# A change to a kernel

A Trainium2 kernel in raw Bass. Each change is traced through the code before it is run; then its result is given, and at the end why.

## The inputs

From the reference program:

~~~python
D_MODEL = 1024
BATCH = 1
SEQ = 256
DEPTH = 2
N_A_LAYERS = DEPTH // 2
N_B_LAYERS = DEPTH - N_A_LAYERS
N_DENSE = (DEPTH + 1) // 2
N_MOE = DEPTH // 2
CONV_K = 31
N_HEADS = 16
HEAD_DIM = D_MODEL // N_HEADS
MOBA_BLOCK = 256
MOBA_TOPK = 3
Q_CHUNK = 32
D_FF = ((8 * D_MODEL // 3 + 255) // 256) * 256
N_EXPERTS = 8
TOP_K_EXPERTS = 2
D_FF_EXPERT = 7 * D_MODEL // 2
ALPHA = (2.0 * DEPTH) ** 0.25
BETA = (8.0 * DEPTH) ** -0.25
LN_EPS = 1e-5
NEG_INF = -1e30
ADA_INIT = 0.5
DEPTH_2 = 1
CHUNK = 64
N_PREV_CHUNKS = 8
BAND = (N_PREV_CHUNKS + 1) * CHUNK
HEAD_DIM_2 = 64
N_HEADS_ATTN = 8
N_HEADS_RWKV = 8
D_ATTN = N_HEADS_ATTN * HEAD_DIM_2
D_RWKV = N_HEADS_RWKV * HEAD_DIM_2
REL_CLIP = 128
DECAY_LORA = 64
AAA_LORA = 64
MV_LORA = 32
GATE_LORA = 160
N_GROUPS = 4
EXPERTS_PER_GROUP = 8
N_EXPERTS_2 = N_GROUPS * EXPERTS_PER_GROUP
TOP_K_IN_GROUP = 2
D_EXPERT = 256
D_PLE = 256
DEEPNORM_ALPHA = (2 * DEPTH_2) ** 0.25
DEEPNORM_BETA = (8 * DEPTH_2) ** -0.25
Q0 = 0
def setup_inputs(seed=0):
    out = dict(first_inputs(seed))
    for name, value in second_inputs(seed + 1).items():
        if name != "x":
            out[name + "_2"] = value
    return out
def setup_inputs(seed=0):
    import zlib
    import numpy as np
    out = dict(_drawn_inputs(seed))
    spreads = {}
    factors = {'ada_b': 3.056,
     'conv_in_b': 4.486,
     'conv_dw_b': 4.397,
     'conv_norm_b': 5.362,
     'conv_out_b': 3.159,
     'kv_ada_b': 4.901,
     'router_b': 2.863,
     'rel_bias_2': 36.92,
     'decay_up_2': 7.658,
     'aaa_base_2': 6.919,
     'k_k_2': 54.183,
     'k_a_2': 8.0,
     'r_k_2': 3.43,
     'gn_g_2': 29.677,
     'gn_b_2': 38.956,
     'router_grp_bias_2': 8.0,
     'router_exp_bias_2': 21.713,
     'w_branch_attn_2': 2.682}
    for name, (base, spread) in spreads.items():
        noise = np.random.default_rng([zlib.crc32(name.encode()), seed]).standard_normal(out[name].shape)
        drawn = base * np.exp(spread * noise) if base else spread * noise
        out[name] = jnp.asarray(drawn.astype(out[name].dtype))
    for name, factor in factors.items():
        out[name] = (out[name] * factor).astype(out[name].dtype)
    return out
~~~

## The kernel

This version passes the check below. Parts that the changes do not touch are left out, as marked.

~~~python
import math
from contextlib import ExitStack
import concourse.bass as bass
from concourse import mybir
F32 = mybir.dt.float32
F32R = mybir.dt.float32r
I32 = mybir.dt.int32
ALU = mybir.AluOpType
ACT = mybir.ActivationFunctionType
AX = mybir.AxisListType.X
P = 128
UNIT = 2048
# ... lines 13 to 18 left out
class Tally:
# ... lines 20 to 23 left out
    def sem(self, name):
        if name not in self.sems:
            self.sems[name] = self.ctx.enter_context(self.nc.semaphore(name.replace(" ", "_")))
        return self.sems[name]
    def mark(self, label, sem, value):
        self.marks[label] = (sem, value)
    def at(self, label):
        if label not in self.marks and not self.known:
            return self.sem("stored"), 1
        sem, value = self.marks.get(label) or self.known[label]
        return self.sem(sem), value
class Engine:
    def __init__(self, tally, eng, name):
        self.t, self.eng, self.name = tally, eng, name
        self.stage = "start"
        self.last = None
    def tick(self, label=None):
        name = f"{self.name} {self.stage}"
        self.t.count[name] = self.t.count.get(name, 0) + 1
        self.last = (name, self.t.count[name])
        if label:
            self.t.mark(label, *self.last)
        return self.t.sem(name)
# ... lines 47 to 60 left out
def col_rows():
    at, n = {}, 0
    for name, rows in (("conv_dw_w", 31), ("conv_dw_b", 1), ("conv_norm_g", 1), ("conv_norm_b", 1),
                       ("conv_out_b", 1), ("conv_in_b", 2), ("ada_b", 12), ("kv_ada_b", 2),
# ... lines 65 to 68 left out
        at[name] = n
        n += rows
    return at, n
def block_pair(nc, A, out, known):
    D, S = 1024, A["x"].shape[1]
    KT, TT = D // P, S // P
# ... lines 75 to 82 left out
    ROW, NROW = col_rows()
    NV = 14
    units = []
    def kmajor(w, c0, cols, kt=KT):
        return w[0:kt * P, c0:c0 + cols].rearrange("(k p) n -> p k n", p=P)
    def add(key, w, c0, cols=256, kt=KT, split=True, r0=0):
        src = w[r0:r0 + kt * P, c0:c0 + cols].rearrange("(k p) n -> p k n", p=P)
        units.append((key, split, kt, cols, src))
    def ada(l, v0, v1):
        for j in range(4 * v0, 4 * v1):
            add(("ada", l, j), A["ada_w"][l], 256 * j, split=False)
    ada(0, 0, 2)
# ... lines 95 to 98 left out
    ada(0, 2, 5)
    for j in range(6):
        add(("ada", 2, j), A["kv_ada_w"], 256 * j, split=False)
    for j in range(4):
        add(("conv_out", j), A["conv_out_w"][0], 256 * j)
    for j in range(6, 8):
        add(("ada", 2, j), A["kv_ada_w"], 256 * j, split=False)
    ada(0, 5, 6)
    w13, w2 = A["ffn_w13"][0], A["ffn_w2"][0]
    late = [("ada", 1, j) for j in range(24)]
    def down(j):
        add(("ffn2", j), w2, 0, D, 2, r0=256 * j)
        for _ in range(3):
            if late:
                key = late.pop(0)
                add(key, A["ada_w"][1], 256 * key[2], split=False)
    for j in range(NP):
        add(("ffn a", j), w13, 256 * j)
        add(("ffn b", j), w13, FF + 256 * j)
# ... lines 118 to 177 left out
    at_unit = {u[0]: n for n, u in enumerate(units)}
# ... lines 179 to 181 left out
    with ExitStack() as ctx:
        T = Tally(nc, ctx, known)
# ... lines 184 to 188 left out
        bank = [ctx.enter_context(nc.psum_tensor(f"bank{i}", [P, 512], F32)) for i in range(8)]
        xT = sb("xT", [P, KT, S])
        arena = nc.sbuf_base
        Hh, Hl = sb("Hh", [P, KT, S], F32R), sb("Hl", [P, KT, S], F32R)
# ... lines 193 to 199 left out
        cols = sb("cols", [P, KT, NROW])
        mods = sb("mods", [P, NV, KT])
# ... lines 202 to 212 left out
        FOLDS = {"ffnin": (0, 0, 4, 3), "kv": (1, 2, 1, 0), "q": (1, 1, 1, 0), "m1": (2, 1, 4, 3)}
# ... lines 214 to 219 left out
        before = sb("before", [P, P])
# ... lines 221 to 246 left out
        def weights(n):
            key, split, kt, c, _ = units[n]
# ... lines 249 to 255 left out
        def take(pe, job, group="A"):
            i = T.rot.get(group, 0)
            T.rot[group] = i + 1
            b = GROUPS[group][i % len(GROUPS[group])]
            if T.occupant.get(b):
                pe.eng.wait_ge(*T.at("ev " + T.occupant[b]))
            T.occupant[b] = job
            T.banks[job] = b
            return bank[b]
        def ps(job):
            return bank[T.known.get("bank", {}).get(job, 0)]
        VEC = lambda l, v: 6 * l + v
        def mod(l, v, kt):
            return mods[:, VEC(l, v), kt:kt + 1]
# ... lines 270 to 277 left out
        def col(name, kt, i=0):
            r = ROW[name] + i
            return cols[:, kt, r:r + 1]
# ... lines 281 to 309 left out
        at_pair = {p: n for n, p in enumerate(pairs)}
        def ada_row(pair):
            r = 2 + 2 * (at_pair[pair] % 3)
            return scr[:, r:r + 2, :].rearrange("p k t -> p (k t)")
        nxt = {"act": 0, "dve": 0}
        def split_hi(act, upto):
            while nxt["act"] <= min(upto, len(units) - 1):
                n = nxt["act"]
                if units[n][4] is None:
                    break
                nxt["act"] += 1
                key, split, kt, c, _ = units[n]
                if not split:
                    continue
                i = split_before[n]
                landed(act, n)
                if i >= SPLIT:
                    act.eng.wait_ge(T.sem("unit_done"), after_split(i - SPLIT) + 1)
                nc.scalar.activation(ring_hi[:, i % SPLIT, 0:kt * c], ring_raw[:, n % RAW, 0:kt * c],
                                     ACT.Copy).then_inc(T.sem("hi_done"), 1)
        def split_lo(dve, upto):
            while nxt["dve"] <= min(upto, len(units) - 1):
                n = nxt["dve"]
                if units[n][4] is None:
                    break
                nxt["dve"] += 1
                key, split, kt, c, _ = units[n]
                if not split:
                    continue
                i = split_before[n]
                landed(dve, n)
                dve.eng.wait_ge(T.sem("hi_done"), i + 1)
                if i >= SPLIT:
                    dve.eng.wait_ge(T.sem("unit_done"), after_split(i - SPLIT) + 1)
                nc.vector.tensor_tensor(ring_lo[:, i % SPLIT, 0:kt * c], ring_raw[:, n % RAW, 0:kt * c],
                                        ring_hi[:, i % SPLIT, 0:kt * c].bitcast(F32),
                                        ALU.subtract).then_inc(T.sem("lo_done"), 1)
        split_units = [n for n, u in enumerate(units) if u[1]]
        after_split = lambda i: split_units[i]
        def attention(pe, name, heads, Q, K, V):
            mm = nc.tensor.matmul
            bank_o = {}
            for i in range(heads + 3):
                if i < heads:
                    h = i
                    b = take(pe, f"{name} s {h}")
                    k, r = h // 2, slice(64 * (h % 2), 64 * (h % 2) + 64)
# ... lines 357 to 360 left out
                if 2 <= i < heads + 2:
                    h = i - 2
                    b = take(pe, f"{name} pT {h}", "B")
# ... lines 364 to 368 left out
                if i >= 3:
                    h = i - 3
                    k, r = h // 2, slice(64 * (h % 2), 64 * (h % 2) + 64)
                    if h % 2 == 0:
                        bank_o[k] = take(pe, f"{name} o {k}", "C")
# ... lines 374 to 376 left out
                    hs = slice(64 * h, 64 * h + 64)
# ... lines 378 to 381 left out
        def rwkv_pe(pe):
            mm = nc.tensor.matmul
            pe.stage = "rwkv"
            def job(name, body, waits=()):
                b = take(pe, name)
# ... lines 387 to 415 left out
            for a in range(TT):
                cs = slice(a * P, (a + 1) * P)
# ... lines 418 to 420 left out
                for q in range(2):
                    r = slice(64 * q, 64 * q + 64)
# ... lines 423 to 462 left out
                ys = take(pe, f"ys {a}", "C")
                for cc in range(2):
                    c = 2 * a + cc
                    b0 = slice(64 * cc, 64 * cc + 64)
                    t64 = slice(a * P + 64 * cc, a * P + 64 * cc + 64)
# ... lines 468 to 479 left out
                    def state(b, i):
                        ks = slice(i * P, (i + 1) * P)
                        mm(b[:, ks], ktok[b0, ks], Vtok[b0, a, ks], start=True, stop=False)
                        return mm(b[:, ks], btok[b0, ks], U[b0, ks], start=False, stop=True)
                    if c < 3:
                        job(f"S {c}", each(4, state))
                yu = take(pe, f"yu {a}", "B")
                pe.eng.wait_ge(*T.at(f"Ark {a} 1"))
                pe.eng.wait_ge(*T.at(f"Arb {a} 1"))
                for h in range(HEADS2):
                    o = yu[64 * (h % 2):64 * (h % 2) + 64, (h // 2) * P:(h // 2 + 1) * P]
                    hs = slice(64 * h, 64 * h + 64)
# ... lines 492 to 498 left out
        def rwkv_act(act):
# ... lines 500 to 535 left out
            for a in range(TT):
# ... lines 537 to 563 left out
                for cc in range(2):
                    c = 2 * a + cc
                    b0 = slice(64 * cc, 64 * cc + 64)
# ... lines 567 to 582 left out
        def rwkv_dve(dve):
# ... lines 584 to 587 left out
            for j in range(2):
                s = slice(2 * j, 2 * j + 2)
# ... lines 590 to 595 left out
            for k in range(4):
                for c in range(4):
                    cs = slice(64 * c, 64 * c + 64)
# ... lines 599 to 632 left out
            for j in range(2):
                s = slice(2 * j, 2 * j + 2)
# ... lines 635 to 641 left out
            for a in range(TT):
                for q in range(2):
# ... lines 644 to 660 left out
                    late = ["mm yu 0"] if a else []
                    masked(f"Arb {n}", by_head(ArbT), m_iu, late)
# ... lines 663 to 669 left out
                    for o, mk in enumerate((m_o32, m_o64)):
# ... lines 671 to 673 left out
                for cc in range(2):
                    c = 2 * a + cc
                    b0 = slice(64 * cc, 64 * cc + 64)
# ... lines 677 to 725 left out
        def tok_parts(m, j):
# ... lines 727 to 731 left out
            h, q = 512 * (j // 2), slice(64 * (j % 2), 64 * (j % 2) + 64)
# ... lines 733 to 737 left out
        def moe_pe(pe, m, H):
# ... lines 739 to 742 left out
            b = take(pe, nm + " logits")
# ... lines 744 to 750 left out
            for j in range(4):
                b = take(pe, f"{nm} tok {j}")
# ... lines 753 to 757 left out
            b = take(pe, nm + " count", "B")
# ... lines 759 to 772 left out
            for i, (hf, part, kk) in enumerate(gather_order):
# ... lines 774 to 810 left out
            def turn(n):
# ... lines 812 to 817 left out
                last.then_inc(pe.tick(f"mm {nm} turn {n}"), 1)
            def down(n):
# ... lines 820 to 826 left out
                for h in range(2):
                    i = m.unit(n, 4 + h)
                    wh, wl = (w.rearrange("p (k n) -> p k n", n=D) for w in halves(i))
                    for c in range(2):
                        o, ns = bank[DOWN + c][:, :], slice(512 * c, 512 * c + 512)
# ... lines 832 to 860 left out
            def scatter(g, blocks):
                for kk in blocks:
                    o = bank[end_bank[kk // 2]][:, (kk % 2) * S:(kk % 2 + 1) * S]
                    for part, y in enumerate((xg_hi, xg_lo)):
# ... lines 865 to 868 left out
            for n in range(m.N):
# ... lines 870 to 872 left out
                if n:
                    turn(n - 1)
# ... lines 875 to 893 left out
            turn(m.N - 1)
# ... lines 895 to 901 left out
        def moe_act(act, m):
# ... lines 903 to 918 left out
            def turned(n):
                eng.wait_ge(*T.at(f"mm {nm} turn {n}"))
# ... lines 921 to 933 left out
            for j in range(4):
                act.eng.wait_ge(*T.at(f"mm {nm} tok {j}"))
                dst, _, src = tok_parts(m, j)
# ... lines 937 to 946 left out
            for i, (hf, part, kk) in enumerate(gather_order):
# ... lines 948 to 982 left out
            split_hi(act, nxt["act"] + 1)
        def moe_dve(dve, m):
# ... lines 985 to 1069 left out
            for hf in range(2):
                cs = slice(512 * hf, 512 * hf + 512)
# ... lines 1072 to 1084 left out
            for i, (hf, which, kk) in enumerate(gather_order):
# ... lines 1086 to 1127 left out
            def hidden(n):
                eng.wait_ge(*T.at(f"{nm} silu {n}"))
                eng.wait_ge(*T.at(f"{nm} up {n} 3"))
                if n >= 2:
                    eng.wait_ge(*T.at(f"mm {nm} turn {n - 2}"))
                g, src = n // m.per, bank[value_bank(n)]
                w = 512 if m.G == 1 else 256
                for e in range(512 // w):
                    cs = slice(e * w, (e + 1) * w)
# ... lines 1137 to 1176 left out
            split_lo(dve, nxt["dve"] + 1)
# ... lines 1178 to 1187 left out
        def rest_sp(sp, m, w_gate, w_up, w_down):
            eng, R = sp.eng, lambda what: T.sem(f"{m.name}_rest_{what}")
            per, total = rest_chunks(eng, m)
            with when_full(sp, m):
                with eng.Fori(0, m.E) as e:
                    with eng.Fori(0, per) as c:
                        n = e * per + c
                        eng.wait_ge(R("dve"), n * 7 + 1)
                        for h in range(2):
                            eng.dma_start(rest_w[:, 4 * h:4 * h + 4, :], w_gate(e, slice(512 * h, 512 * h + 512), c))\
                               .then_inc(R("load"), 16)
                        eng.wait_ge(R("pe"), n * 4 + 2)
                        for h in range(2):
                            eng.dma_start(rest_w[:, 4 * h:4 * h + 4, :], w_up(e, slice(512 * h, 512 * h + 512), c))\
# ... lines 1202 to 1277 left out
        for j in range(8, 20):
            conv_order.append(("ada", j))
            for _ in range(8):
# ... lines 1281 to 1296 left out
        def conv_pool(pool):
            pool.eng.wait_ge(*T.at("ev cols 1"))
            for n, (k, i) in enumerate(pe_taps):
# ... lines 1300 to 1305 left out
        def conv_act(act, row_out):
            for what, which in conv_order:
                if what == "ada" and which % 2:
                    row_out(0, which // 2)
# ... lines 1310 to 1337 left out
        def softmax_rest(dve, name, heads, bias, lo, hi):
            tt, ts, stt = nc.vector.tensor_tensor, nc.vector.tensor_scalar, nc.vector.scalar_tensor_tensor
            dve.eng.wait_ge(*T.at("alibi"))
            for i in range(heads + 5):
                if i < heads:
# ... lines 1343 to 1355 left out
                    for m, (c0, w) in enumerate(((0, P), (P, 2 * P))):
                        nc.vector.tensor_reduce(sm[:, m:m + 1], pr[:, h % 3, c0:c0 + w], AX, ALU.max,
                                                         negate=True).then_inc(dve.tick(f"{name} max {h}"), 1)
                if 1 <= i < heads + 1:
# ... lines 1360 to 1364 left out
                    for m, (c0, w) in enumerate(((0, P), (P, 2 * P))):
# ... lines 1366 to 1374 left out
        def _(eng):
# ... lines 1376 to 1383 left out
            sources = [
# ... lines 1385 to 1388 left out
                ("ada_b", A["ada_b"].rearrange("a (r d) -> (a r) d", d=D), 12, D),
                ("kv_ada_b", A["kv_ada_b"].rearrange("(r d) -> r d", d=D), 2, D),
# ... lines 1391 to 1398 left out
            for name, src, n, width in sources:
                r = ROW[name]
                small_load("rows landed", rows[r:r + n, 0:width], src)
            r = ROW["tok_mix_2"] + 1
# ... lines 1403 to 1405 left out
            for name in ("decay_base_2", "aaa_base_2", "k_k_2", "k_a_2", "gn_g_2", "gn_b_2"):
                r = ROW[name]
                small_load("rows landed", rows[r:r + 1, 0:512], A[name])
            r = ROW["r_k_2"]
# ... lines 1410 to 1432 left out
            def spread():
                sp.eng.wait_ge(*T.at("m1 done"))
                sp.eng.wait_ge(*T.at("rel ready"))
                for h in range(HEADS2):
                    row = rel[h:h + 1, :]
                    src = bass.AP(row.tensor, row.offset + P - 1, [list(row.ap[0]), [-1, P], [1, S]])
# ... lines 1439 to 1446 left out
            for n, (key, split, kt, c, src) in enumerate(units):
# ... lines 1448 to 1492 left out
        def _(eng):
# ... lines 1494 to 1563 left out
        def _(eng):
# ... lines 1565 to 1576 left out
            def columns(key, job, Xh, Xl, fresh=None):
                n = at_unit[key]
                kt, c = units[n][2], units[n][3]
                jobs = [job] if c <= 2 * P else [f"{job}.{i}" for i in range(c // (2 * P))]
                banks = [take(pe, i) for i in jobs]
                ready(n)
                wh, wl = weights(n)
                for blk in range(c // P):
                    o = banks[blk // 2][:, (blk % 2) * S:(blk % 2 + 1) * S]
                    for k in range(kt):
# ... lines 1587 to 1589 left out
                        cs = slice(blk * P, (blk + 1) * P)
# ... lines 1591 to 1596 left out
            def rows_of(key, job, Xh, Xl):
                n = at_unit[key]
                b = take(pe, job)
# ... lines 1600 to 1602 left out
                for t in range(TT):
                    o = b[:, t * c:(t + 1) * c]
                    ts = slice(t * P, (t + 1) * P)
# ... lines 1606 to 1611 left out
            def adaptive(l, j, turned):
                n = at_unit[("ada", l, j)]
                if j % 2 == 0:
                    take(pe, f"ada {l} {j // 2}")
                b = bank[T.banks[f"ada {l} {j // 2}"]]
                ready(n)
                w, _ = weights(n)
# ... lines 1619 to 1622 left out
                unit_end(last, n, f"ada {l} {j // 2}" if j % 2 else None)
                if j % 2:
                    to_turn.append((l, j // 2))
                    if turned and len(to_turn) > 1:
                        turn_row(turned)
            def turn_row(turned):
                l, p = to_turn.pop(0)
                o = turned(l, p)
                pe.eng.wait_ge(*T.at(f"row {l} {p}"))
                for i in range(4):
                    last = mm(o[:, i:i + 1], ada_row((l, p))[:, i * P:(i + 1) * P], ones[:, 0:1],
                              start=True, stop=True)
                last.then_inc(pe.tick(f"mm turn {l} {p}"), 1)
            def transposes(job, pairs, group="A"):
                b = take(pe, job, group)
# ... lines 1638 to 1640 left out
            def ln_stats(name, z):
                b = take(pe, "ln " + name)
# ... lines 1643 to 1647 left out
                b = take(pe, "lv " + name)
# ... lines 1649 to 1655 left out
            for j in range(2):
                transposes(f"cols {j}", [(k, rows[:, (4 * j + k) * P:(4 * j + k + 1) * P]) for k in range(4)])
            pe.eng.wait_ge(*T.at("x landed"))
            x_in = tB[:, :, :].rearrange("p (a k) t -> p a (k t)", a=TT)
            for j in range(4):
                transposes(f"x {j}", [(2 * k + a, x_in[:, a, (2 * j + k) * P:(2 * j + k + 1) * P])
                                      for k in range(2) for a in range(TT)])
            pe.stage = "conv"
            pe.eng.wait_ge(*T.at("ccol"))
            pe.eng.wait_ge(*T.at("routing constants"))
            b = take(pe, "turn first", "B")
            first = lambda l, p: b[:, 4 * p:4 * p + 4]
            for j in range(8):
                adaptive(0, j, first)
            turn_row(first)
            pe.eng.wait_ge(*T.at("Hh conv"))
            pe.eng.wait_ge(*T.at("Hl conv"))
            for j in range(4):
                columns(("conv a", j), f"conv a {j}", Hh, Hl)
                columns(("conv g", j), f"conv g {j}", Hh, Hl)
            b2 = take(pe, "turn rest", "B")
            rest = lambda l, p: b2[:, 4 * (p - 4):4 * (p - 4) + 4]
            for what, which in conv_order:
                if what == "ada":
                    adaptive(0, which, rest)
                    continue
                k, i = which
                if i == 0:
                    dw = take(pe, f"dw {k}", "C")
                    pe.eng.wait_ge(*T.at(f"ev conv a {k // 2}"))
                pe.eng.wait_ge(*T.at(f"diag {k} {i}"))
                last = mm(dw[:, 0:S], diag[k, i], uT[:, k, i:i + S], start=(i == 0), stop=(i == TAPS - 1))
                if i == TAPS - 1:
                    last.then_inc(pe.tick(f"mm dw {k}"), 1)
            turn_row(rest)
            ln_stats("conv", tA)
            for j in range(6):
                adaptive(2, j, None)
            pe.eng.wait_ge(*T.at("Gh conv"))
            pe.eng.wait_ge(*T.at("Gl conv"))
            for j in range(4):
# ... lines 1697 to 1710 stand in the diff
            def turned(l, p):
                if p % 2 == 0:
                    take(pe, f"turn {l} {p // 2}")
                return bank[T.banks[f"turn {l} {p // 2}"]][:, 4 * (p % 2):4 * (p % 2) + 4]
            def ffn_down(j):
                n = at_unit[("ffn2", j)]
                pe.eng.wait_ge(*T.at(f"fh {j}"))
                pe.eng.wait_ge(*T.at(f"fl {j}"))
                ready(n)
                wh, wl = weights(n)
                for cb in range(KT):
                    cs = slice(cb * P, (cb + 1) * P)
                    o = acc[cb // 2][:, (cb % 2) * S:(cb % 2 + 1) * S]
                    for k in range(2):
                        g = 2 * (j % 4) + k
                        first = j == 0 and cb % 2 == 0 and k == 0
                        end = j == NP - 1 and k == 1
                        mm(o, wh[:, k, cs], Gh[:, g, :], start=first, stop=False, skip_group_check=True)
                        mm(o, wh[:, k, cs], Gl[:, g, :], start=False, stop=False, skip_group_check=True)
                        last = mm(o, wl[:, k, cs], Gh[:, g, :], start=False, stop=end, skip_group_check=True)
                unit_end(last, n)
                T.mark(f"ffn down {j}", "unit_done", n + 1)
                for _ in range(3):
                    if late:
                        adaptive(1, late.pop(0), turned)
                        if not late:
                            turn_row(turned)
# ... lines 1738 to 1743 stand in the diff
            ln_stats("ln1", tA)
            pe.stage = "attn"
            for j in range(4):
                columns(("k", j), f"k {j}", Hh, Hl, None if j else "kv")
            for j in range(4):
                rows_of(("v", j), f"v {j}", Hh, Hl)
            pe.eng.wait_ge(*T.at("Gh q"))
            pe.eng.wait_ge(*T.at("Gl q"))
            for j in range(4):
                columns(("q", j), f"q {j}", Gh, Gl)
            attention(pe, "a1", HEADS, tD, tB, tC[:, :, :].rearrange("p (a k) t -> p a (k t)", a=TT))
            pe.eng.wait_ge(*T.at("Hh wo"))
            pe.eng.wait_ge(*T.at("Hl wo"))
            for j in range(4):
                columns(("wo", j), f"wo {j}", Hh, Hl)
            ln_stats("ln2", tA)
            pe.stage = "m1"
            moe_pe(pe, m1, tD)
            rest_pe(pe, m1, tD)
            ln_stats("ln3", tA)
            pe.stage = "b2"
            ln_stats("ln4", tA)
            for j in range(8):
                columns(("rw", j), f"rw {j}", Hh, Hl, None if j else "b2")
            for j in range(2):
                rows_of(("v2", j), f"v2 {j}", Hh, Hl)
            for key in ("q2", "k2"):
                for j in range(2):
                    columns((key, j), f"{key} {j}", Hh, Hl)
            for j in range(4):
                columns(("ga", j), f"ga {j}", Hh, Hl)
            attention(pe, "a2", HEADS2, Q2, K2, V2)
            pe.eng.wait_ge(*T.at("Gh b2"))
            pe.eng.wait_ge(*T.at("Gl b2"))
            for j in range(2):
                columns(("wa", j), f"wa {j}", Gh[:, 0:4, :], Gh[:, 4:8, :])
            rwkv_pe(pe)
            for j in range(4):
                columns(("gb", j), f"gb {j}", Hh, Hl)
# ... lines 1783 to 1786 left out
            pe.eng.wait_ge(*T.at("Hh mix"))
            pe.eng.wait_ge(*T.at("Hl mix"))
            for j in range(4):
                columns(("w_out", j), f"w_out {j}", Hh, Hl)
# ... lines 1791 to 1795 left out
            pe.stage = "ple"
            pe.eng.wait_ge(*T.at("p landed"))
            transposes("pT", [(2 * k + a, p_in[:, a, k * P:(k + 1) * P]) for k in range(2) for a in range(TT)])
            for j in range(4):
                columns(("pg", j), f"pg {j}", Hh, Hl, None if j else "ple")
            pe.eng.wait_ge(*T.at("Gh ple"))
            pe.eng.wait_ge(*T.at("Gl ple"))
            columns(("pp", 0), "pp", Gh[:, 0:2, :], Gl[:, 0:2, :])
            ln_stats("ln7", tA)
            for a in range(TT):
                for j in range(2):
                    for k in range(4):
                        pe.eng.wait_ge(*T.at(f"f out {4 * j + k}"))
                    transposes(f"out {a} {j}", [(k, tD[:, 4 * j + k, a * P:(a + 1) * P]) for k in range(4)])
        @block.scalar
        def _(eng):
            act = Engine(T, eng, "act")
            run = nc.scalar.activation
            def halves_hi(name, dst, src):
                for j in range(4):
                    act.eng.wait_ge(*T.at(f"f {name} {j}"))
                    run(dst[:, 2 * j:2 * j + 2, :], src[:, 2 * j:2 * j + 2, :], ACT.Copy).then_inc(act.tick(f"hi {name} {j}"), 1)
            def ln(name):
                for h in range(4):
                    act.eng.wait_ge(*T.at(f"centred {name} {h}"))
                    run(tC[:, 2 * h:2 * h + 2, :], tA[:, 2 * h:2 * h + 2, :], ACT.Square)\
                        .then_inc(act.tick(f"square {name} {h}"), 1)
                act.eng.wait_ge(*T.at("eps"))
                run(warm[:, :], eps[:, 0:1], ACT.Sqrt)
                act.eng.wait_ge(*T.at(f"mm var {name}"))
                act.eng.wait_ge(*T.at("eps"))
                run(stat[:, 0, :], ps("lv " + name)[:, 0:S], ACT.Sqrt, bias=eps[:, 0:1]).then_inc(act.tick(f"ev lv {name}"), 1)
                T.mark(f"std {name}", *act.last)
            def affine_hi(name, of, dst):
                for k in range(KT):
                    act.eng.wait_ge(*T.at(f"normed {of} {k // 2}"))
                    g, b = affine_of(name, k)
                    run(dst[:, k, :], tA[:, k, :], ACT.Identity, scale=g, bias=b).then_inc(act.tick(f"hi {name} {k}"), 1)
            def affine_odd(name, of, dst, label):
                for k in range(1, KT, 2):
# ... lines 1836 to 1843 stand in the diff
                    act.eng.wait_ge(*T.at("mm turn %d %d" % pairs[n - 3]))
                run(ada_row((l, p)), ps(f"ada {l} {p}")[:, :], ACT.Copy).then_inc(act.tick(f"ev ada {l} {p}"), 1)
                T.mark(f"row {l} {p}", *act.last)
            split_hi(act, 0)
            for j in range(2):
                act.eng.wait_ge(*T.at(f"mm cols {j}"))
                run(cols[:, 4 * j:4 * j + 4, :],
                             ps(f"cols {j}")[:, :].rearrange("p (k r) -> p k r", r=P)[:, :, 0:NROW], ACT.Copy).then_inc(act.tick(f"ev cols {j}"), 1)
            act.eng.wait_ge(*act.own())
            act.eng.wait_ge(*T.at("c padded"))
            run(cpad[:, :, 0], cols[:, :, ROW["c"]], ACT.Silu).then_inc(act.tick("ccol"), 1)
            for j in range(4):
                act.eng.wait_ge(*T.at(f"mm x {j}"))
                run(xT[:, 2 * j:2 * j + 2, :], ps(f"x {j}")[:, :].rearrange("p (k t) -> p k t", k=2),
                             ACT.Copy).then_inc(act.tick(f"ev x {j}"), 1)
            act.stage = "conv"
            for p in range(4):
                row_out(0, p)
            halves_hi("conv", Hh, tD)
            T.mark("Hh conv", *act.last)
            for j in range(4):
                split_hi(act, at_unit[("conv g", j)] + 2)
                act.eng.wait_ge(*T.at(f"mm conv g {j}"))
                for b in range(2):
                    k = 2 * j + b
                    run(tC[:, k, :], ps(f"conv g {j}")[:, b * S:(b + 1) * S], ACT.Sigmoid,
                                 bias=col("conv_in_b", k, 1)).then_inc(act.tick(f"ev conv g {j}"), 1)
# ... lines 1871 to 1876 stand in the diff
                    run(tD[:, k, :], tA[:, k, :], ACT.Silu, bias=col("conv_norm_b", k),
                                 scale=col("conv_norm_g", k)).then_inc(act.tick(), 1)
                T.mark(f"f convo {j}", *act.last)
                act.eng.wait_ge(*act.own())
# ... lines 1881 to 1887 stand in the diff
                    act.eng.wait_ge(*T.at(f"mm {job} {j}"))
                    act.eng.wait_ge(*T.at(f"mods {l} {v}"))
                    for b in range(2):
                        k = 2 * j + b
                        run(tB[:, k, :], ps(f"{job} {j}")[:, b * S:(b + 1) * S], ACT.Identity,
                                     scale=mod(l, v, k), bias=gb[:, k:k + 1] if bias else 0.0).then_inc(act.tick(f"ev {job} {j}"), 1)
                    T.mark(f"gated {job} {j}", *act.last)
# ... lines 1895 to 1903 stand in the diff
                if j < NP:
                    split_hi(act, at_unit[("ffn b", j)] + 2)
                    act.eng.wait_ge(*T.at(f"mm ffn a {j}"))
                    if j >= 4:
                        act.eng.wait_ge(*T.at(f"fh {j - 4}"))
                        act.eng.wait_ge(*T.at(f"fl {j - 4}"))
                    run(tB[:, 2 * (j % 4):2 * (j % 4) + 2, :],
                                 ps(f"ffn a {j}")[:, :].rearrange("p (k t) -> p k t", k=2), ACT.Silu).then_inc(act.tick(f"ev ffn a {j}"), 1)
                    act.eng.wait_ge(*T.at(f"f ffn {j}"))
                    if j >= 4:
                        act.eng.wait_ge(*T.at(f"ffn down {j - 4}"))
                    g = 2 * (j % 4)
                    run(Gh[:, g:g + 2, :], tC[:, g:g + 2, :], ACT.Copy).then_inc(act.tick(f"fh {j}"), 1)
                if j:
                    for _ in range(3):
                        if late:
                            i = late.pop(0)
                            if i % 2:
                                row_out(1, i // 2)
            split_hi(act, at_unit[("ffn2", NP - 1)] + 3)
            for i in range(4):
                act.eng.wait_ge(*T.at(f"ffn down {NP - 1}"))
                act.eng.wait_ge(*T.at("mods 0 5"))
                for b in range(2):
                    k = 2 * i + b
                    run(tB[:, k, :], ps(f"ffn acc {i}")[:, b * S:(b + 1) * S], ACT.Identity,
                                 scale=mod(0, 5, k)).then_inc(act.tick(f"ev ffn acc {i}"), 1)
                T.mark(f"gated ffn {i}", *act.last)
            ln("ln1")
            act.stage = "attn"
            affine_hi("kv", "ln1", Hh)
            affine_hi("q", "ln1", Gh)
            T.mark("Gh q", *act.last)
            for j in range(4):
                split_hi(act, at_unit[("k", j)] + 2)
                act.eng.wait_ge(*T.at(f"mm k {j}"))
                if j == 0:
                    act.eng.wait_ge(*T.at("Gl q"))
                run(tB[:, 2 * j:2 * j + 2, :], ps(f"k {j}")[:, :].rearrange("p (k t) -> p k t", k=2),
# ... lines 1943 to 1945 left out
            for j in range(4):
                split_hi(act, at_unit[("v", j)] + 2)
# ... lines 1948 to 1951 left out
            for j in range(4):
                split_hi(act, at_unit[("q", j)] + 2)
# ... lines 1954 to 1957 left out
            softmax_exp(act, "a1", HEADS, Hh)
            T.mark("Hh wo", *act.last)
# ... lines 1960 to 1972 left out
            affine_hi("b2", "ln4", Hh)
            for j in range(8):
                split_hi(act, at_unit[("rw", j)] + 2)
# ... lines 1976 to 1982 left out
            for j in range(2):
                split_hi(act, at_unit[("v2", j)] + 2)
# ... lines 1985 to 1987 left out
            for key, dst, sc in (("q2", Q2, 0.125), ("k2", K2, 1.0)):
                for j in range(2):
                    split_hi(act, at_unit[(key, j)] + 2)
# ... lines 1991 to 1994 left out
            for j in range(4):
                split_hi(act, at_unit[("ga", j)] + 2)
# ... lines 1997 to 2002 left out
            split_hi(act, at_unit[("wa", 1)] + 2)
            rwkv_act(act)
            act.stage = "b2 end"
            for j in range(4):
                split_hi(act, at_unit[("gb", j)] + 2)
# ... lines 2008 to 2012 left out
            split_hi(act, at_unit[("wb", 1)] + 2)
            halves_hi("mix", Hh, tC)
            T.mark("Hh mix", *act.last)
            for j in range(4):
                split_hi(act, at_unit[("w_out", j)] + 2)
# ... lines 2018 to 2024 left out
            affine_hi("ple", "ln6", Hh)
            act.eng.wait_ge(*T.at("mm pT"))
            run(Gh[:, 0:2, :], ps("pT")[:, :].rearrange("p (k t) -> p k t", k=2), ACT.Copy).then_inc(act.tick("Gh ple"), 1)
            for j in range(4):
                split_hi(act, at_unit[("pg", j)] + 2)
# ... lines 2030 to 2042 left out
        def _(eng):
            dve = Engine(T, eng, "dve")
            tt, ts, stt = nc.vector.tensor_tensor, nc.vector.tensor_scalar, nc.vector.scalar_tensor_tensor
            def halves_lo(name, dst, src, hi):
                for j in range(4):
                    s = slice(2 * j, 2 * j + 2)
                    dve.eng.wait_ge(*T.at(f"hi {name} {j}"))
                    tt(dst[:, s, :], src[:, s, :], hi[:, s, :].bitcast(F32), ALU.subtract).then_inc(dve.tick(), 1)
            def affine_lo(name, f, dst, hi):
                for j in range(4):
# ... lines 2053 to 2055 left out
                    s = slice(2 * j, 2 * j + 2)
# ... lines 2057 to 2063 left out
            def fold_in(name):
                i, l, vs, vb = FOLDS[name]
                g, b = cols[:, :, ROW["ln_g"] + i], cols[:, :, ROW["ln_b"] + i]
                o = fold[:, list(FOLDS).index(name), :, :]
                dve.eng.wait_ge(*T.at(f"mods {l} {vs}"))
                dve.eng.wait_ge(*T.at(f"mods {l} {vb}"))
                tt(o[:, 0, :], g, mods[:, VEC(l, vs), :], ALU.mult).then_inc(dve.tick(), 1)
                tt(o[:, 1, :], b, mods[:, VEC(l, vs), :], ALU.mult).then_inc(dve.tick(), 1)
                dve.eng.wait_ge(*dve.own())
                tt(o[:, 1, :], o[:, 1, :], mods[:, VEC(l, vb), :], ALU.add).then_inc(dve.tick(f"fold {name}"), 1)
            def modulate(name, l, vs, vb, dst):
                dve.eng.wait_ge(*T.at(f"mods {l} {vs}"))
                dve.eng.wait_ge(*T.at(f"mods {l} {vb}"))
# ... lines 2077 to 2079 left out
            def ln(name):
                b = ps("ln " + name)
                dve.eng.wait_ge(*T.at(f"mm mean {name}"))
                for h in range(4):
                    s = slice(2 * h, 2 * h + 2)
                    tt(tA[:, s, :], tA[:, s, :], b[:, 0:S].unsqueeze(1).to_broadcast([P, 2, S]), ALU.subtract)\
                        .then_inc(dve.tick(f"centred {name} {h}"), 1)
                T.mark("ev ln " + name, *dve.last)
                dve.eng.wait_ge(*T.at(f"std {name}"))
                nc.vector.reciprocal(stat[:, 1, :], stat[:, 0, :]).then_inc(dve.tick(), 1)
                dve.eng.wait_ge(*dve.own())
                for h in range(4):
                    s = slice(2 * h, 2 * h + 2)
                    dve.eng.wait_ge(*T.at(f"square {name} {h}"))
                    tt(tA[:, s, :], tA[:, s, :], stat[:, 1, :].unsqueeze(1).to_broadcast([P, 2, S]),
                                ALU.mult).then_inc(dve.tick(f"normed {name} {h}"), 1)
                dve.eng.wait_ge(*dve.own())
            def affine(g, b, i):
                dve.eng.wait_ge(*dve.own())
                for k in range(KT):
                    ts(xT[:, k, :], tA[:, k, :], col(g, k, i), col(b, k, i), ALU.mult, ALU.add).then_inc(dve.tick(), 1)
                T.mark(f"x {g} {i}", *dve.last)
                dve.eng.wait_ge(*dve.own())
            def residual(name, job, key, l=None):
                for j in range(4):
                    if key:
                        split_lo(dve, at_unit[(key, j)] + 2)
                    dve.eng.wait_ge(*T.at(f"gated {job} {j}"))
                    for k in (2 * j, 2 * j + 1):
                        stt(tA[:, k, :], xT[:, k, :], ALPHA, tB[:, k, :], ALU.mult, ALU.add).then_inc(dve.tick(f"z {name} {k}"), 1)
            split_lo(dve, 0)
            dve.eng.wait_ge(*T.at("ev cols 1"))
            for l in range(2):
                for v in (1, 2, 4, 5):
                    c = cols[:, :, ROW["ada_b"] + VEC(l, v)]
                    nc.vector.tensor_scalar(c, c, 1.0, None, ALU.add).then_inc(dve.tick(), 1)
            c = cols[:, :, ROW["kv_ada_b"] + 1]
            nc.vector.tensor_scalar(c, c, 1.0, None, ALU.add).then_inc(dve.tick("bias"), 1)
            dve.stage = "conv"
            def biased(job, vectors):
                for i, (l, v) in enumerate(vectors):
                    dve.eng.wait_ge(*T.at(f"mm turn {l} {2 * v + 1}"))
                for i, (l, v) in enumerate(vectors):
                    row = ROW["ada_b"] + VEC(l, v) if l < 2 else ROW["kv_ada_b"] + v
                    tt(mods[:, VEC(l, v), :], ps(job)[:, 8 * i:8 * i + 8], cols[:, :, row], ALU.add)\
# ... lines 2125 to 2130 stand in the diff
                dve.eng.wait_ge(*T.at(f"ev x {j}"))
            modulate("conv", 0, 1, 0, tD)
            halves_lo("conv", Hl, tD, Hh)
            T.mark("Hl conv", *dve.last)
            done = {}
            for j in range(4):
                split_lo(dve, at_unit[("conv g", j)] + 2)
                dve.eng.wait_ge(*T.at(f"mm conv a {j}"))
                dve.eng.wait_ge(*T.at(f"gate {j}"))
                dve.eng.wait_ge(*T.at("u padded"))
                for b in range(2):
                    k = 2 * j + b
                    stt(uT[:, k, PAD:PAD + S], ps(f"conv a {j}")[:, b * S:(b + 1) * S],
                                 col("conv_in_b", k), tC[:, k, :], ALU.add, ALU.mult).then_inc(dve.tick(f"ev conv a {j}"), 1)
                dve.eng.wait_ge(*dve.own())
                if j < 3:
                    conv_dve(dve, range(0, 2), done, 10)
            conv_dve(dve, range(0, 2), done)
# ... lines 2149 to 2168 stand in the diff
                    dve.eng.wait_ge(*T.at(f"ev ffn a {j}"))
                    if j >= 4:
                        dve.eng.wait_ge(*T.at(f"fh {j - 4}"))
                        dve.eng.wait_ge(*T.at(f"ffn down {j - 4}"))
                    g = 2 * (j % 4)
                    tt(tC[:, g:g + 2, :], tB[:, g:g + 2, :],
                                ps(f"ffn b {j}")[:, :].rearrange("p (k t) -> p k t", k=2), ALU.mult).then_inc(dve.tick(f"ev ffn b {j}"), 1)
                    T.mark(f"f ffn {j}", *dve.last)
                    dve.eng.wait_ge(*T.at(f"fh {j}"))
                    tt(Gl[:, g:g + 2, :], tC[:, g:g + 2, :], Gh[:, g:g + 2, :].bitcast(F32),
                                ALU.subtract).then_inc(dve.tick(f"fl {j}"), 1)
                if j:
                    for _ in range(3):
                        if late:
                            i = late.pop(0)
                            if i == 23 or (i >= 5 and i % 4 == 1):
                                split_lo(dve, at_unit[("ada", 1, i)] + 2)
                                v = 5 if i == 23 else (i - 5) // 4
                                biased(f"turn 1 {v}", [(1, v)])
            split_lo(dve, at_unit[("ffn2", NP - 1)] + 3)
            for name in ("kv", "q", "m1"):
                fold_in(name)
            residual("ln1", "ffn", None)
            ln("ln1")
            dve.stage = "attn"
            affine_lo("kv", tD, Hl, Hh)
            T.mark("Hl kv", *dve.last)
            affine_lo("q", tB, Gl, Gh)
            T.mark("Gl q", *dve.last)
            affine("ln_g", "ln_b", 1)
            for key in ("k", "v", "q"):
                for j in range(4):
                    split_lo(dve, at_unit[(key, j)] + (2 if key == "q" and j == 3 else 2))
            softmax_rest(dve, "a1", HEADS, lambda h, c0, w: (alibi[:, c0:c0 + w], 2.0 ** (-8.0 * (h + 1) / HEADS)), Hl, Hh)
            T.mark("Hl wo", *dve.last)
            T.mark("a1 done", *dve.last)
            residual("ln2", "wo", "wo")
            ln("ln2")
            dve.stage = "m1"
# ... lines 2208 to 2218 left out
            affine_lo("b2", xT, Hl, Hh)
# ... lines 2220 to 2223 left out
            for j in range(8):
                split_lo(dve, at_unit[("rw", j)] + 2)
# ... lines 2226 to 2238 left out
            for key, n in (("v2", 2), ("q2", 2), ("k2", 2), ("ga", 4)):
                for j in range(n):
                    split_lo(dve, at_unit[(key, j)] + 2)
# ... lines 2242 to 2248 left out
            split_lo(dve, at_unit[("wa", 1)] + 2)
# ... lines 2250 to 2258 left out
            for j in range(4):
                split_lo(dve, at_unit[("gb", j)] + 2)
            dve.eng.wait_ge(*T.at("gate b"))
            for j in range(2):
                split_lo(dve, at_unit[("wb", j)] + 2)
# ... lines 2264 to 2270 left out
            halves_lo("mix", Hl, tC, Hh)
            T.mark("Hl mix", *dve.last)
            for j in range(4):
                split_lo(dve, at_unit[("w_out", j)] + 2)
# ... lines 2275 to 2289 left out
            affine_lo("ple", xT, Hl, Hh)
# ... lines 2291 to 2295 left out
            for j in range(4):
                split_lo(dve, at_unit[("pg", j)] + 2)
            for j in range(4):
                dve.eng.wait_ge(*T.at(f"gate p {j}"))
                dve.eng.wait_ge(*T.at(f"mm pp.{j}"))
                s = slice(2 * j, 2 * j + 2)
# ... lines 2302 to 2309 left out
_INS = ["x", "c", "ada_w", "ada_b", "ln_g", "ln_b", "conv_in_w", "conv_in_b", "conv_dw_w", "conv_dw_b",
        "conv_norm_g", "conv_norm_b", "conv_out_w", "conv_out_b", "kv_ada_w", "kv_ada_b", "w_kv", "w_q", "w_o",
# ... lines 2312 to 2316 left out
def kernel(**inputs):
# ... lines 2318 to 2329 left out
    _, known = program({})
    nc, _ = program(known)
    r = _run(nc, [arrays], core_ids=[0])
    return r.results[0]["out_0"]
~~~

## The check

Each version is built for the chip and then run in the instruction-level simulator with its race detector on. The run must end, and the outputs must be finite and agree with the reference within bounds. A version can fail by a data race, a semaphore race, a deadlock, NaN or inf, wrong values, a read of memory that it has not written, or a refusal by the build. The simulator fills memory that was never written with NaN and refuses most reads of bytes that still belong to an earlier tile.

## Change 1, to the kernel above

~~~diff
--- before.py
+++ after.py
@@ -1697,14 +1697,12 @@
                 columns(("conv_out", j), f"out0 {j}", Gh, Gl)
                 if j == 0:
                     b3 = take(pe, "turn kv", "B")
-                    kv = lambda l, p: b3[:, 4 * (p if l else 4 + p - 10):][:, 0:4]
+                    kv = lambda l, p: b3[:, 4 * p:4 * p + 4]
                     for _ in range(3):
                         turn_row(kv)
             ln_stats("ln0", tA)
             for l, j in [(2, 6), (2, 7)] + [(0, j) for j in range(20, 24)]:
                 adaptive(l, j, None)
-            for _ in range(3):
-                turn_row(kv)
             pe.stage = "ffn"
             acc = [take(pe, f"ffn acc {i}", "D") for i in range(4)]
             late = list(range(24))
@@ -1738,6 +1736,10 @@
             for j in range(NP):
                 columns(("ffn a", j), f"ffn a {j}", Hh, Hl, None if j else "ffnin")
                 columns(("ffn b", j), f"ffn b {j}", Hh, Hl)
+                if j == 0:
+                    b4 = take(pe, "turn late")
+                    for i in range(3):
+                        turn_row(lambda l, p: b4[:, 4 * i:4 * i + 4])
                 if j:
                     ffn_down(j - 1)
             ffn_down(NP - 1)
@@ -1836,8 +1838,8 @@
                     act.eng.wait_ge(*T.at(f"normed {of} {k // 2}"))
                     g, b = affine_of(name, k)
                     run(dst[:, k, :], tA[:, k, :], ACT.Identity, scale=g, bias=b).then_inc(act.tick(f"{label} {k}"), 1)
-            def row_out(l, p):
-                split_hi(act, at_unit[("ada", l, 2 * p + 1)] + 2)
+            def row_out(l, p, ahead=2):
+                split_hi(act, at_unit[("ada", l, 2 * p + 1)] + ahead)
                 act.eng.wait_ge(*T.at(f"mm ada {l} {p}"))
                 n = at_pair[(l, p)]
                 if n >= 3:
@@ -1871,6 +1873,7 @@
                 T.mark(f"gate {j}", *act.last)
             conv_act(act, row_out)
             ln("conv")
+            split_hi(act, at_unit[("conv_out", 0)])
             for j in range(4):
                 act.eng.wait_ge(*T.at(f"normed conv {j}"))
                 for k in (2 * j, 2 * j + 1):
@@ -1881,7 +1884,7 @@
                 run(Gh[:, 2 * j:2 * j + 2, :], tD[:, 2 * j:2 * j + 2, :], ACT.Copy).then_inc(act.tick(f"hi convo {j}"), 1)
             T.mark("Gh conv", *act.last)
             for p in range(3):
-                row_out(2, p)
+                row_out(2, p, 0)
             def gated(l, v, key, job, bias=None):
                 for j in range(4):
                     split_hi(act, at_unit[(key, j)] + 2)
@@ -1895,9 +1898,10 @@
             act.eng.wait_ge(*T.at("gb"))
             gated(0, 2, "conv_out", "out0", True)
             ln("ln0")
+            split_hi(act, at_unit[("ffn a", 0)])
+            affine_hi("ffnin", "ln0", Hh)
             for l, p in ((2, 3), (0, 10), (0, 11)):
-                row_out(l, p)
-            affine_hi("ffnin", "ln0", Hh)
+                row_out(l, p, 0)
             act.stage = "ffn"
             late = list(range(24))
             for j in range(NP + 1):
@@ -2125,6 +2129,13 @@
                         .then_inc(dve.tick("ev " + job), 1)
                 for l, v in vectors:
                     T.mark(f"mods {l} {v}", *dve.last)
+            def biased_half(job, i, l, p):
+                v, ks = p // 2, slice(4 * (p % 2), 4 * (p % 2) + 4)
+                row = ROW["ada_b"] + VEC(l, v) if l < 2 else ROW["kv_ada_b"] + v
+                dve.eng.wait_ge(*T.at(f"mm turn {l} {p}"))
+                tt(mods[:, VEC(l, v), ks], ps(job)[:, 4 * i:4 * i + 4], cols[:, ks, row], ALU.add)\
+                    .then_inc(dve.tick("ev " + job), 1)
+                T.mark(f"mods {l} {v}", *dve.last)
             dve.eng.wait_ge(*T.at("bias"))
             biased("turn first", [(0, 0), (0, 1)])
             for j in range(4):
@@ -2149,20 +2160,26 @@
             conv_dve(dve, range(2, KT - PE_BLOCKS), done)
             biased("turn rest", [(0, v) for v in range(2, 5)])
             ln("conv")
+            split_lo(dve, at_unit[("conv_out", 0)])
             halves_lo("convo", Gl, tD, Gh)
             T.mark("Gl conv", *dve.last)
             dve.eng.wait_ge(*T.at("mods 0 2"))
             tt(gb[:, :], cols[:, :, ROW["conv_out_b"]], mods[:, VEC(0, 2), :], ALU.mult).then_inc(dve.tick("gb"), 1)
             fold_in("ffnin")
+            for p in range(3):
+                biased_half("turn kv", p, 2, p)
             residual("ln0", "out0", "conv_out")
             ln("ln0")
+            split_lo(dve, at_unit[("ffn a", 0)])
             affine_lo("ffnin", tD, Hl, Hh)
             T.mark("Hl ffn", *dve.last)
             affine("ln_g", "ln_b", 0)
-            biased("turn kv", [(2, 0), (2, 1), (0, 5)])
             dve.stage = "ffn"
             late = list(range(24))
             for j in range(NP + 1):
+                if j == 1:
+                    for i, pair in enumerate(((2, 3), (0, 10), (0, 11))):
+                        biased_half("turn late", i, *pair)
                 if j < NP:
                     split_lo(dve, at_unit[("ffn b", j)] + 2)
                     dve.eng.wait_ge(*T.at(f"mm ffn b {j}"))
~~~

### Trace

1. Hunks, in order.
 - PE conv_out: `kv` becomes `b3[:, 4 * p:4 * p + 4]`, and three later `turn_row(kv)` calls leave.
 - PE ffn: at j == 0 a group-A bank `turn late` is taken and three `turn_row` calls fill columns 0:12.
 - ACT `row_out` gains `ahead=2`.
 - ACT gains `split_hi` up to `conv_out 0` after `ln("conv")`; `row_out(2, p, 0)` for p = 0..2.
 - ACT gains `split_hi` up to `ffn a 0`; `affine_hi("ffnin")` moves ahead of the rows (2,3), (0,10), (0,11).
 - DVE gains `biased_half`, which adds four columns of `mods` from one PSUM piece.
 - DVE gains two `split_lo` calls, three `biased_half("turn kv", ...)` before `residual("ln0")`, and three `biased_half("turn late", ...)` at j == 1. `biased("turn kv", ...)` leaves.

2. `kv` indices. `adaptive(2, j, None)` for j = 0..5 appends (2,0), (2,1), (2,2) to `to_turn`. The three pops write b3[:, 0:4], [4:8], [8:12]. DVE passes i = p, so it reads 0:4, 4:8, 8:12. The layout matches, and [P,4] bank columns, `mods[:, VEC, ks]` and `cols[:, ks, row]` agree in shape. One PSUM input and one SBUF input are legal for VectorE.

3. `turn late`. After `ln_stats("ln0")`, `to_turn` receives (2,3), (0,10), (0,11). `ffn_down`, which appends the l = 1 pairs, first runs at j = 1, so the three pops at j = 0 take exactly these. The lambda captures `i`, but `turned(l, p)` is called inside the same iteration, giving 0:4, 4:8, 8:12. DVE enumerates the same pairs with i = 0..2. Indices close.

4. Size of group A. The `GROUPS` line is left out. `columns(("pp", 0), "pp", ...)` takes `pp.0`..`pp.3` before any matmul, so A needs four banks. The ffn accumulators hold four D banks through the loop while A takes continue, so A is disjoint from D. With eight banks, A has four.

5. Could the early splits deadlock? `conv_out 0` must land, and its load depends on earlier units leaving the raw ring (RAW is left out). PE takes `ln conv`, `lv conv`, `ada 2 0`, `ada 2 1`, `ada 2 2` in A. The last reuses the `ln conv` bank, whose eviction is `T.mark("ev ln " + name, *dve.last)`, before ACT can finish `ln("conv")`. The first two reuse the banks of earlier conv rows, which `conv_act` has evicted. PE can therefore finish the six ada units without anything beyond the ACT split.
 On DVE, `biased_half` waits for turns that follow `columns(("conv_out", 0), ...)`. That unit needs its low half, which the added `split_lo(dve, at_unit[("conv_out", 0)])` now issues earlier. No cycle.

6. The same question for `ffn a 0`. PE's `ada 2 3`, `ada 0 10`, `ada 0 11` reuse the banks of `out0 2`, `out0 3` and `ln ln0`. All three are evicted independently of the new ACT split. Then `ffn a 0` reuses `lv ln0`, `ffn b 0` reuses `ada 2 3`, and `turn late` reuses `ada 0 10`; both of the latter are freed by `row_out`, which waits for no ffn matmul. `row 2 3` is made before ACT enters its ffn loop, so PE's wait inside `turn_row` can be met.

7. Bank `turn late` is next reused by `ada 1 1`, taken in `ffn_down(1)` at j = 2. DVE evicts it at the start of its j = 1 trip. `T.at("ev turn late")` comes from the known marks and is the value of the third `biased_half`. Closed.

8. Row slots in `scr`. The `pairs` list is left out; if it follows unit order, `row_out(2, 3, 0)` waits `mm turn 2 0`, and `row_out(1, 0)` waits `mm turn 2 3`, now issued after `ffn b 0`. Neither needs a later ACT instruction. The removed +2 look-ahead is made up by the `split_hi` calls in `gated` and in the ffn loop.

9. Marks. `mods 2 0` ends at p = 1, `mods 2 1` at (2,3), `mods 0 5` at (0,11). `fold_in("kv")` and `fold_in("q")` run after the ffn loop; ACT's scale by mod(0, 5) waits `mods 0 5`. No reader precedes its half. `gb` and `fold_in("ffnin")` use vectors from `turn rest`.

10. PSUM sharing of b3. The old `biased` first ran `for i, (l, v) in enumerate(vectors): dve.eng.wait_ge(...)` over all vectors, and only then read the bank. The new helper has one wait, `dve.eng.wait_ge(*T.at(f"mm turn {l} {p}"))`, followed at once by `tt(..., ps(job)[:, 4 * i:4 * i + 4], ...)`. For p = 0 that admits the read after four matmuls of (2,0).
 What is PE doing then? Its next call is `turn_row(kv)` for (2,1), which waits only `row 2 1` from ACT and writes b3[:, 4:8] over all 128 partitions. Nothing makes PE wait for `ev turn kv` between the turns; `take` ran once, before them.

11. Does different-column access excuse it? The Trainium skill's PSUM page says a collision is by bank and 32-partition quadrant, disjoint columns included, and that TensorE writes against VectorE reads must be guarded by bank. Both accesses cover all four quadrants of b3. The p = 1 read against the (2,2) matmuls has the same gap.

12. Could another chain order them? ACT's rows (2,0)..(2,2) all precede `gb`'s wait on ACT and owe nothing to `biased_half`. DVE's waits before p = 0 include `hi convo`, `hi_done` and earlier mods, and none of them is on these turns. No line orders DVE's p = 0 read with PE's (2,1) writes.
 The timing is also close. PE needs `Gl conv` from DVE and then 48 matmuls of `out0 0`, so DVE, after a few tiny operations, is probably already sitting at `mm turn 2 0` when it fires. PE continues with (2,1) at that moment.

13. `turn late` has the same form. At j = 1 DVE waits `mm turn 2 3` and reads columns 0:4 while (0,10) may be written to the same bank. DVE's earlier `mm ffn b 0` wait is before all three turns, so it orders nothing here. It is less likely to overlap in time, since DVE first does the ffn 0 products.

14. Weighing. Indices, splits, bank rotation and marks close on the printed lines. The fault met first is the unguarded read of b3 by VectorE beside TensorE's next turn, a PSUM bank conflict that no semaphore orders; `turn late` repeats it. The bytes are disjoint, so values would agree if conflicts by bank went unchecked. The forecast is a data race reported on the `turn kv` bank.

Verdict before the run: it fails with a data race (chance of passing: 27 in 100).

### Result

The version failed with a data race.

~~~text
PsumBankConflict: PSUM bank conflict (core 0): DVE READ(bank4) and the earlier PE WRITE(bank4) both use PSUM bank 4, partitions 0-31, and nothing orders them: the earlier instruction is PE instruction #825 and engine DVE is only synchronized with PE instructions through #817.
Prior Instruction I-3746 :  PE Matmult out=[dt.float32@bank4_set+11:[[512, 128], [1, 1]]] in=[dt.float32@ones_set:[[128, 128], [1, 1]], dt.float32@scr_set+896:[[2048, 128], [1, 128]]] start_tensor_calc=True stop_tensor_calc=True tile_size=(128, 128) tile_position=(0, 0)  update:S[pe_conv]++1
Current Instruction I-21071 : DVE TensorTensor wait:S[pe_conv]>=16 out=[dt.float32@mods_set+96:[[112, 128], [1, 4]]] in=[dt.float32@bank4_set:[[512, 128], [1, 4]], dt.float32@cols_set+49:[[624, 128], [78, 4]]] op=AluOpType.add  update:S[dve_conv]++1
~~~

## Trying a fix

Steps 10 to 12 found this fault: the DVE read of bank4 columns 0:4 waits pe_conv >= 16, while PE Matmult #825 writes column 11. Step 13 names `turn late`. Each bank's last turn must precede its first DVE read.

~~~diff
--- before.py
+++ after.py
@@ -2167,4 +2167,5 @@
             tt(gb[:, :], cols[:, :, ROW["conv_out_b"]], mods[:, VEC(0, 2), :], ALU.mult).then_inc(dve.tick("gb"), 1)
             fold_in("ffnin")
+            dve.eng.wait_ge(*T.at("mm turn 2 2"))
             for p in range(3):
                 biased_half("turn kv", p, 2, p)
@@ -2179,4 +2180,5 @@
             for j in range(NP + 1):
                 if j == 1:
+                    dve.eng.wait_ge(*T.at("mm turn 0 11"))
                     for i, pair in enumerate(((2, 3), (0, 10), (0, 11))):
                         biased_half("turn late", i, *pair)
~~~

Both waits cover the last matmul into their bank before DVE reads it, and the next `take` of either bank waits for its eviction. The new risk is a deadlock: the turns need only ACT rows and units whose low halves DVE has already issued, so none shows. A fault hidden behind the first, in the early splits or the shifted group-A rotation, rests partly on left-out lines and remains possible. Chance of passing: 84 in 100.

The patched version passed the check.

The run confirms that the `bank4` conflict is gone and that no deadlock arises; the patched version was not run on a chip. The two waits cure the fault and give up only overlap within a bank. The forecast's "need only ACT rows and units" omits a need: PE also waits for DVE's `Gl conv`, which precedes the new wait. Neither wait was run alone, so the second is supported by the printed lines.

## Why change 1 failed

The Trainium skill's PSUM page gives the deciding rule: TensorE and VectorE must be kept apart by bank and quadrant, disjoint columns included. The old `biased` met it by waiting for every vector's turn before its first read. A run on a chip could go wrong whenever the accesses overlap: by the same page, hardware does not arbitrate or stall, raises `PSUM_COLLISION`, and colliding reads mostly return wrong data.

The trace in hindsight. The forecast of the failure was right. Step 10 decided it, and step 11 supplied the bank rule. Steps 10 and 12 follow (2,1); the message names (2,2), which the same missing wait leaves unordered.

Step 7 is false where it says "taken in `ffn_down(1)` at j = 2". `ffn_down(0)`, called in trip j = 1, runs `adaptive` for (1, 0), (1, 1) and (1, 2); the last takes `ada 1 1`, the fourth A take after `turn late`. Its conclusion stands, since `take` waits for `ev turn late`.

Step 13's second fault is real in the printed lines, but no message shows it; the patched version closes it with `mm turn 0 11`. The passing run agrees with steps 5 and 6 that no deadlock arises. Steps 4 and 8 rested partly on left-out lines, and step 12's timing was a guess.

To carry over. When a wait for all producers of a PSUM bank is split into one wait per piece, check whether TensorE may still be writing later pieces of that bank, in the same 32-partition quadrants, while VectorE reads an earlier one; disjoint columns do not separate them.
